# A change to a kernel

A Trainium2 kernel in Tile. Each change is traced through the code before it is run; then its result is given, and at the end why.

## The inputs

From the reference program:

~~~python
D_MODEL = 1024
BATCH = 1
SEQ = 2048
DEPTH = 1
DEC_BATCH = 8
DEC_SEQ = 1
PAST_LEN = 16384
PAGE_SIZE = 128
MIX_W = D_MODEL
GROUP_W = MIX_W // 2
RET_HEADS = 4
RET_DK = GROUP_W // RET_HEADS
RET_DV = GROUP_W // RET_HEADS
HG_HEADS = 4
HG_DK = GROUP_W // HG_HEADS
HG_DV = GROUP_W // HG_HEADS
N_IN_COLS = 8 * GROUP_W
CHUNK = 64
ROPE_BASE = 10000.0
NORM_EPS = 1e-6
kernel_name = "retention_hgrn2_parallel_heads_step"
_drawn_inputs = setup_inputs
def setup_inputs(seed: int = 0) -> dict:
    key = jax.random.key(seed)
    ks = jax.random.split(key, 12)
    f32 = jnp.float32
    return {
        "x_prompt": jax.random.normal(ks[0], (BATCH, SEQ, D_MODEL), f32),
        "x_sample": jax.random.normal(ks[1], (DEC_BATCH, DEC_SEQ, D_MODEL), f32),
        "state_ret": 0.3 * jax.random.normal(ks[2], (DEPTH, DEC_BATCH, RET_HEADS, RET_DK, RET_DV), f32),
        "state_hgrn": 0.3 * jax.random.normal(ks[3], (DEPTH, DEC_BATCH, HG_HEADS, HG_DK, HG_DV), f32),
        "norm_g": 1.0 + 0.01 * jax.random.normal(ks[4], (DEPTH, D_MODEL), f32),
        "w_in": jax.random.normal(ks[5], (DEPTH, D_MODEL, N_IN_COLS), f32) * D_MODEL ** -0.5,
        "ret_norm_g": 1.0 + 0.01 * jax.random.normal(ks[6], (DEPTH, GROUP_W), f32),
        "hg_norm_g": 1.0 + 0.01 * jax.random.normal(ks[7], (DEPTH, GROUP_W), f32),
        "hg_lb": 0.5 * jax.random.normal(ks[8], (DEPTH + 1, GROUP_W), f32),
        "w_out": jax.random.normal(ks[9], (DEPTH, 2 * GROUP_W, D_MODEL), f32) * (2 * GROUP_W) ** -0.5 * 0.5,
        "final_norm_g": 1.0 + 0.01 * jax.random.normal(ks[10], (D_MODEL,), f32),
    }
def setup_inputs(seed=0):
    import zlib
    import numpy as np
    out = dict(_drawn_inputs(seed))
    spreads = {}
    factors = {'norm_g': 11.37, 'ret_norm_g': 63.413, 'hg_norm_g': 62.221, 'final_norm_g': 33.311}
    for name, (base, spread) in spreads.items():
        noise = np.random.default_rng([zlib.crc32(name.encode()), seed]).standard_normal(out[name].shape)
        drawn = base * np.exp(spread * noise) if base else spread * noise
        out[name] = __import__('jax').numpy.asarray(drawn.astype(out[name].dtype))
    for name, factor in factors.items():
        out[name] = (out[name] * factor).astype(out[name].dtype)
    return out
~~~

## The kernel

This version passes the check below. Parts that the changes do not touch are left out, as marked.

~~~python
from contextlib import ExitStack
import numpy as np
import concourse.bass as bass
import concourse.tile as tile
from concourse import mybir
from concourse._compat import with_exitstack
from concourse.masks import make_identity
F32 = mybir.dt.float32
F32R = mybir.dt.float32r
U8 = mybir.dt.uint8
AF = mybir.ActivationFunctionType
ALU = mybir.AluOpType
# ... lines 13 to 18 left out
HALF = T // 2
# ... lines 20 to 34 left out
def step_kernel(ctx, tc, a, out):
# ... lines 36 to 40 left out
    wp = ctx.enter_context(tc.tile_pool(name="wp", bufs=3))
    rawp = ctx.enter_context(tc.tile_pool(name="rawp", bufs=6))
# ... lines 43 to 60 left out
    w_sums_dram = [
        {op: dr.tile([P, 4, GW], F32, tag=f"ws{n}{op}", name=f"ws{n}{op}") for op in ("T1", "T2", "T3", "T4")}
# ... lines 63 to 86 left out
    lbraw = packed("hg_lb").rearrange("p (h two) -> p h two", two=2)
# ... lines 88 to 99 left out
    def hi_lo(h, l, src):
        act.activation(h, src, AF.Copy)
        dve.tensor_tensor(l, src, h.bitcast(F32), op=ALU.subtract)
    def split(r, name):
        h = wp.tile([P, D], F32R, tag="wh", name=name + "h")
        l = wp.tile([P, D], F32R, tag="wl", name=name + "l")
        hi_lo(h, l, r)
# ... lines 107 to 124 left out
    def w_fetch():
        n = len(w_ready)
        w_raw[n] = rawp.tile([P, D], F32, tag="raw", name=f"wr{n}")
# ... lines 128 to 158 left out
        r = rawp.tile([P, 2, 512], F32, tag="raw", name=f"xr{blk}{kp}")
# ... lines 160 to 164 left out
    def x_split(blk, kp, r):
        xh, xl = x_cur[blk]
        kk = slice(2 * kp, 2 * kp + 2)
        hi_lo(xh[:, kk, :512], xl[:, kk, :512], r)
    V_ORDER = [4, 5, 6, 7, 2, 3, 0, 1]
    TOK = V_ORDER + [1, 2, 4, 5, 3, 6, 7, 0] + list(range(8))
    N_V = len(V_ORDER)
    vctx = ExitStack()
    vq = vctx.enter_context(tc.tile_pool(name="vq", bufs=1))
# ... lines 174 to 185 left out
    for op in ("T2", "T3", "T1", "B22", "T4"):
        Bop[op] = [vt.tile([P, 4, GW], F32R, tag=op + t, name=op + t) for t in "hl"]
    b12 = [[wp.tile([P, 2, GW], F32R, tag="w" + t, name=f"B12{t}{n}") for n in range(2)] for t in "hl"]
    def wv(op, k):
        if op == "B12":
            return [t[k // 2][:, k % 2] for t in b12]
        return [t[:, k] for t in Bop[op]]
    bank_n = [0]
    def bank(shape, name, at=None):
        if at is not None:
            return ((ps_pj, ps_lv, ps_o)[at]).tile(shape, F32, tag=("pj", "lv", "o")[at], name=name)
# ... lines 197 to 202 left out
        xr[i] = [rawp.tile([P, 4, 2 * P], F32, tag="raw", name=f"xr{i}{j}") for j in range(2)]
# ... lines 204 to 207 left out
            sraw[i] = [rawp.tile([P, 2, 4, P], F32, tag="raw", name=f"S{n}_{i}") for n in range(2)]
            for n, r in enumerate(sraw[i]):
                sp.dma_start(r, s_dram[p][n])
    def spooled(i):
        return i >= 2 * N_V or (i >= N_V and TOK[i] not in TOK[:2])
    def same(i):
        return 0 < i < len(TOK) and TOK[i] == TOK[i - 1]
    def slot(i):
        return (i - sum(same(n) for n in range(i + 1))) % 2
# ... lines 217 to 219 left out
        st[i, j] = [vq.tile([P, GW], F32, tag="xn", name=f"xn{c}{h}", bufs=2) for h in range(2)]
# ... lines 221 to 246 left out
    def tok_ops(i, held=None, mid=None):
        store = held.append if held is not None else lambda f: f()
        r0, r1 = xr[i]
        for j, r in enumerate((r0, r1)):
# ... lines 251 to 259 left out
            hi_lo(ablk[0][:, bb], ablk[1][:, bb], ra)
# ... lines 261 to 267 left out
        ta, tb = (rawp.tile([P, 2, 4, P], F32, tag="raw", name=f"S{n}_{i}") for n in range(2))
        s2, s3, s1, s4 = ta[:, 0], ta[:, 1], tb[:, 0], tb[:, 1]
        dve.tensor_tensor(s1, a21, a22, op=ALU.add)
        dve.tensor_tensor(s2, s1, a11, op=ALU.subtract)
        dve.tensor_tensor(s3, a11, a21, op=ALU.subtract)
        dve.tensor_tensor(s4, a12, s2, op=ALU.subtract)
# ... lines 274 to 292 left out
    PRODUCTS = [("A11", "B11"), ("A12", "B21"), ("S2", "T2"), ("S3", "T3"), ("S1", "T1"), ("S4", "B22"), ("A22", "T4")]
# ... lines 294 to 298 left out
    CHAIN = [("A11", "B11", "a"), ("A12", "B21", "b"), ("S2", "T2", "a"), ("S1", "T1", "c"),
             ("S3", "T3", "a"), ("S4", "B22", "c"), ("A22", "T4", "a")]
    CHAIN_LAST = [("A11", "B11", "a"), ("A12", "B21", "b"), ("S2", "T2", "a"), ("A22", "T4", "d"),
                  ("S3", "T3", "a"), ("S4", "B22", "e"), ("S1", "T1", "c")]
    def turn(dst, src, cs, name):
        x = src.rearrange("p (h two d) -> p h two d", two=2, d=64)
        y = dst.rearrange("p (h two d) -> p h two d", two=2, d=64)
        t1, t2 = (vq.tile([P, GW], F32, tag="xn", name=f"t{n}{name}", bufs=2) for n in range(2))
        u = t2.rearrange("p (h two d) -> p h two d", two=2, d=64)
# ... lines 308 to 319 left out
        rot[i] = vq.tile([P, 2, P], F32, tag="rot", name=f"rot{i}", bufs=2)
        sp.dma_start(rot[i], a["rot"][TOK[i]])
    rot = {}
    def v_pair(i, after):
        n_set = i // N_V
# ... lines 325 to 354 left out
        for n, (x, w, b) in enumerate(CHAIN_LAST if last else CHAIN):
            first = b not in banks
            if first:
                banks[b] = bank([P, GW], f"pv{i}{b}", 0 if b == "a" else 2 if b == "b" and n_set < 2 else 1)
            ps = banks[b]
            for k in range(4):
                three(ps, av(i, x, k), wv(w, k), first and k == 0, k == 3, not first)
                if k == 1:
                    for f in after.get(n - 0.5, ()):
                        f()
            if n == 0:
                keep("s1", ps)
            elif n == 1:
                emit(ca, 0, ps, "s1")
            elif n == 2:
                keep("u2", ps)
            elif last:
                if n == 4:
                    keep("u3", ps)
                    emit(ca + 1, 0, banks["d"], "u3")
                elif n == 5:
                    dve.tensor_tensor(box["u2"], box["u2"], ps, op=ALU.add)
                elif n == 6:
                    emit(ca + 1, 1, ps, "u3")
                    emit(ca, 1, ps, "u2")
            elif n == 3:
                keep("p5", ps)
            elif n == 4:
                emit(ca + 1, 1, ps, "p5")
            elif n == 5:
                emit(ca, 1, ps, "u2")
            else:
                emit(ca + 1, 0, ps, None)
            for f in after.get(n, ()):
                f()
    q_wait = []
    def q_flip():
        c, o = q_wait.pop(0)
        pt = ps_tr.tile([P, 4, P], F32, tag="tr", name=f"pqt{c}")
        for h in range(NH):
            pe.transpose(pt[:, h], o[:, h * P : (h + 1) * P], ident)
        t = vq.tile([P, GW], F32, tag="vo", name=f"qt{c}", bufs=3)
        act.activation(t, pt.rearrange("p a b -> p (a b)"), AF.Copy)
        sp.dma_start(qt_dram[c], t)
    x0r = {}
    def tok_load0(i, k0):
        tag = {0: "s1", 4: "u2", 2: "rv", 6: "vo"}[k0]
        r = vq.tile([P, GW], F32, tag=tag, name=f"x0r{i}{k0}", bufs=3 if tag == "vo" else 1)
        x0r[i, k0] = r.rearrange("p (k t) -> p k t", k=2)
        sp.dma_start(x0r[i, k0], a["x_t"][V_ORDER[i], :, k0 : k0 + 2])
    def x_split0(i, k):
        r = x0r[i, k - k % 2][:, k % 2].rearrange("p (o t) -> p o t", t=P)
        if k < 4:
            parts = [(*(t[:, 3 * i, k] for t in ablk), r[:, 0]), (*(t[:, k] for t in a21[i]), r[:, 1])]
        else:
            parts = [(*(t[:, 3 * i + 1 : 3 * i + 3, k % 4] for t in ablk), r)]
        for h, l, x in parts:
            act.activation(h, x, AF.Copy, scale=g_in[:, k : k + 1])
            dve.scalar_tensor_tensor(
                l, x, g_in[:, k : k + 1], h.bitcast(F32), op0=ALU.mult, op1=ALU.subtract
            )
    wr = {}
    def wv_load(k, cuts=1):
        pl, tag = {3: (wp, "wh"), 7: (wp, "wl")}.get(k, (rawp, "raw"))
        wr[k] = pl.tile([P, 2, GW], F32, tag=tag, name=f"wvr{k}")
        for j in range(cuts):
            n = 2 // cuts
            sp.dma_start(
                wr[k][:, j * n : (j + 1) * n],
                a["w_v"][k, :, j * n * GW : (j + 1) * n * GW].rearrange("p (g n) -> p g n", n=GW),
            )
    def wv_split(k):
        for ty in range(2):
            h, l = wv(f"B{k // 4 + 1}{ty + 1}", k % 4)
            hi_lo(h, l, wr[k][:, ty])
    def w_sums(r0, r1):
        b11, b12, b21, b22 = (r[:, g] if hasattr(r, "shape") else r[g] for r in (r0, r1) for g in range(2))
        dve.tensor_tensor(b11, b12, b11, op=ALU.subtract)
        dve.tensor_tensor(b12, b22, b12, op=ALU.subtract)
        dve.tensor_tensor(b22, b22, b11, op=ALU.subtract)
        dve.tensor_tensor(b21, b21, b22, op=ALU.subtract)
        return ("T2", b22), ("T3", b12), ("T1", b11), ("T4", b21)
    def wv_comb(k):
# ... lines 438 to 443 stand in the diff
                tags = (f"zh{j}", f"zl{j}") if k % 2 else ("rk", "rg")
                wr[kk] = [vq.tile([P, GW], F32, tag=t, name=f"wgr{n}{kk}{t}") for t in tags]
                for g, r in enumerate(wr[kk]):
                    sp.dma_start(r, a[f"w_{n}"][kk, :, g * GW : (g + 1) * GW])
            else:
                wr[kk] = rawp.tile([P, 2, GW], F32, tag="raw", name=f"wgr{n}{kk}")
                sp.dma_start(wr[kk].rearrange("p g n -> p (g n)"), a[f"w_{n}"][kk])
    pgd = {}
    def wg_decode(n, k):
        if n not in pgd:
            pgd[n] = ps_o.tile([P, 256], F32, tag="o", name=f"pgd{n}")
        for kk in (k, k + 4):
            halves = wr[kk] if isinstance(wr[kk], list) else [wr[kk][:, g] for g in range(2)]
            four(pgd[n], xs[:, kk], halves, kk == 0, kk == KT - 1)
    def wg_spool(n, k):
        for op, r in w_sums(wr[k], wr[k + 4]):
            sp.dma_start(w_sums_dram[n][op][:, k], r)
    def wg_decode_out(n):
        t, u = (vq.tile([NB, GW], F32, tag="vo", name=f"gd{n}{ty}", bufs=3) for ty in range(2))
        for ty, x in enumerate((t, u)):
            for m in range(2):
                j = 2 * ty + m
                act.activation(x[:, m * 256 : m * 256 + 256], pgd[n][32 * j : 32 * j + NB], AF.Copy)
        act.activation(u, u, AF.Silu)
        hd = NH * (n - 1)
        (act if n == 1 else sp).dma_start(dg_dram[hd : hd + NH].rearrange("u b d -> b u d"), u.rearrange("b (u d) -> b u d", d=P))
        r = vq.tile([NB, GW], F32, tag="rv", name=f"gdr{n}")
        rotd = vq.tile([NB, GW], F32, tag="rk", name=f"rotd{n}")[:, :P]
        sp.dma_start(rotd, a["rotd"])
        turn(r, t, rotd, f"d{n}")
        dec_rot[n] = r
    dec_rot = {}
    def wg_decode_turn(n):
        pt = ps_tr.tile([P, NH, NB], F32, tag="tr", name=f"pdr{n}")
        for h in range(NH):
            pe.transpose(pt[:, h], dec_rot[n][:, h * P : (h + 1) * P], ident[:NB, :NB])
        act.activation((None, dq, dk)[n][:, :NH], pt, AF.Copy)
    wg_raw = {}
    def wg_fetch(m, op):
        wg_raw[op] = []
        g_sums = w_sums_dram[m]
        if op not in g_sums:
            k0, c0 = 4 * (int(op[1]) - 1), GW * (int(op[2]) - 1)
        for n in range(2):
            if op in g_sums:
                kk = slice(2 * n, 2 * n + 2)
                r = Bop[op][1][:, kk].bitcast(F32)
                pool.dma_start(r, g_sums[op][:, kk])
            else:
                r = rawp.tile([P, 2, GW], F32, tag="raw", name=f"wg{m}{op}{n}")
                kk = slice(k0 + 2 * n, k0 + 2 * n + 2)
                sp.dma_start(r, a[f"w_{m}"][kk, :, c0 : c0 + GW].rearrange("k p n -> p k n"))
            wg_raw[op].append(r)
    def wg_split(op):
        h, l = Bop[op]
        for n, r in enumerate(wg_raw[op]):
            kk = slice(2 * n, 2 * n + 2)
            hi_lo(h[:, kk], l[:, kk], r)
    def decode_inputs():
        msd = sm.tile([NB, 2], F32, tag="msd", name="msd")
        for h in range(2):
            r = vq.tile([NB, GW], F32, tag="xn", name=f"xns{h}", bufs=2)
            sp.dma_start(r, a["x_sample"][:, h * GW : (h + 1) * GW])
            act.activation(r, r, AF.Square, accum_out=msd[:, h : h + 1])
        pool.tensor_tensor(msd[:, 0:1], msd[:, 0:1], msd[:, 1:2], op=ALU.add)
        rsqrt_mean(rsd[:, 1:2], msd[:, 0:1], D, EPS)
        pool.tensor_scalar(rsd[:, 0:1], rsd[:, 1:2], KSCALE, None, op0=ALU.mult)
    def four(ps, x, w, first, last):
        for j in range(4):
            ww = w[j // 2] if isinstance(w, list) else w[:, j // 2 * 512 : j // 2 * 512 + 512]
            pe.matmul(
                ps[32 * j : 32 * j + x.shape[1]], x, ww[:, j % 2 * 256 : j % 2 * 256 + 256], start=first, stop=last
            )
    pvd = []
    def decode_values(k):
        if not pvd:
            pvd.append(bank([P, 256], "pvd"))
        four(pvd[0], xs[:, k], wr[k].rearrange("p a b -> p (a b)"), k == 0, k == KT - 1)
    def decode_values_out():
        for ty in range(2):
            t = vq.tile([NB, GW], F32, tag="vo", name=f"vd{ty}", bufs=3)
            for n in range(2):
                j = 2 * ty + n
                act.activation(t[:, n * 256 : n * 256 + 256], pvd[0][32 * j : 32 * j + NB], AF.Copy)
            dve.tensor_scalar(t, t, rsd[:, ty : ty + 1], None, op0=ALU.mult)
            sp.dma_start(vd_dram[ty], t)
    def decode_spread():
        pt = ps_tr.tile([P, NB], F32, tag="tr", name="prsd")
        pe.transpose(pt, rsd[:, 1:2].to_broadcast([NB, P]), ident[:NB, :NB])
        rb = sm.tile([P, NB], F32, tag="rbd", name="rbd", bufs=1)
        act.activation(rb, pt, AF.Copy)
        dve.tensor_tensor(xs, xs, rb.unsqueeze(1).to_broadcast([P, KT, NB]), op=ALU.mult)
    def x_decode():
        xh1, xl1 = x_cur[1]
        hi_lo(xh1[:, :, 512:520], xl1[:, :, 512:520], xs)
    def plain_out(i, c, ty, ps):
        cc = 2 * V_ORDER[i] + c
        o = vq.tile([P, GW], F32, tag="vo", name=f"vp{cc}{ty}", bufs=3)
        act.activation(o, ps, AF.Copy, scale=rs_all[:, cc : cc + 1])
        v_out(0, cc, ty, o)
    def plain_k(i, ps, c, ty, k, first, last):
        three(ps, av(i, f"A{c + 1}{k // 4 + 1}", k % 4), wv(f"B{k // 4 + 1}{ty + 1}", k % 4), first, last)
    tok_load0(0, 0)
    wv_load(0, 2)
    tok_load0(0, 4)
    wv_load(4, 2)
    for k in (0, 4):
        x_split0(0, k)
        wv_split(k)
    wv_load(1)
    wv_load(5)
    for k in (1, 5):
        x_split0(0, k)
        wv_split(k)
    tok_load0(0, 2)
    tok_load0(0, 6)
    wv_load(2)
    wv_load(6)
    sp.dma_start(pk, a["pack"])
    dve.tensor_tensor(xs, xs, g_in.unsqueeze(2).to_broadcast([P, KT, NB]), op=ALU.mult)
    stats(0)
    wv_load(3)
    wv_load(7)
    for kk in (2, 3):
        for k in (kk, kk + 4):
            x_split0(0, k)
            wv_split(k)
    for k in (0, 4, 2, 6):
        tok_load0(1, k)
    stats(1)
    stats(2)
    decode_inputs()
    for k in range(KT):
        x_split0(1, k)
    pv0 = {(c, ty): bank([P, GW], f"pv0{c}{ty}") for c in range(2) for ty in range(2)}
    for kk in range(4):
        for k in (kk, kk + 4):
            for ty in range(2):
                for c in range(2):
                    plain_k(0, pv0[c, ty], c, ty, k, k == 0, k == KT - 1)
        if kk == 3:
            for k in range(KT):
                decode_values(k)
    for c in range(2):
        for ty in range(2):
            plain_out(0, c, ty, pv0[c, ty])
    wv_comb(0)
# ... lines 591 to 597 stand in the diff
            for k in range(KT):
                plain_k(1, ps, c, ty, k, k == 0, k == KT - 1)
            plain_out(1, c, ty, ps)
            if (c, ty) == (0, 0):
                spread(2)
                held = []
                stats_load(3, 0)
                stats_sum(3, 0)
                stats_load(3, 1)
                tok_ops(2, held, lambda: stats_sum(3, 1))
                stats_end(3)
                tok_load(3)
# ... lines 610 to 616 stand in the diff
    act.activation(lb1, lbd, AF.Sigmoid, scale=-1.0)
    dve.tensor_scalar(lb1, lb1, 0.5, None, op0=ALU.mult)
    dve.tensor_tensor(lb, lb, lb1, op=ALU.add)
    dve.tensor_scalar(lbd, lb1, -1.0, None, op0=ALU.mult)
    lm = vq.tile([P, GW], F32, tag="rv", name="lm")[:, : len(SMALL) * 16]
    sp.dma_start(lm, a["lmask"])
    dve.tensor_copy(lmask, lm)
    x_raw = {}
    rk, rb_of = {}, {}
    zz = {}
    def r_begin():
        for x, tag in (("kT", "zl0"), ("rA", "zh1"), ("rS", "zl1")):
            zz[x] = vq.tile([P, GW], F32, tag=tag, name=x)
    heads = [slice(h * P, (h + 1) * P) for h in range(NH)]
    def r_load(c, x):
        pl, tag = (rawp, "raw") if (c, x) == (2 * N_V - 1, "g") else (vq, "r" + x)
        rb_of[c, x] = pl.tile([P, GW], F32, tag=tag, name=f"r{x}{c}")
        src = qt_dram[c] if x == "q" else vg_dram["vg".index(x)][c // CH]["vg".index(x)][c % CH]
        sp.dma_start(rb_of[c, x], src)
    def r_flip(c):
        pt = ps_tr.tile([P, 4, P], F32, tag="tr", name=f"pkt{c}")
        for h, cc in enumerate(heads):
            pe.transpose(pt[:, h], rk[c][:, cc], ident)
        act.activation(zz["kT"], pt.rearrange("p a b -> p (a b)"), AF.Copy)
        for h, cc in enumerate(heads):
            act.activation(rk[c][:, cc], rk[c][:, cc], AF.Copy, scale=gkd[:, h : h + 1])
    def r_score(c):
        pa = ps_o.tile([P, 4, P], F32, tag="o", name=f"par{c}")
        for h, cc in enumerate(heads):
            pe.matmul(pa[:, h], zz["kT"][:, cc], rb_of[c, "q"][:, cc], start=True, stop=True)
        for h, cc in enumerate(heads):
            dve.scalar_tensor_tensor(zz["rA"][:, cc], pa[:, h], gk[:, h : h + 1], causal, op0=ALU.mult, op1=ALU.mult)
    def r_update(c):
        pu = ps_o.tile([P, 4, P], F32, tag="o", name=f"pur{c}")
        for h, cc in enumerate(heads):
            pe.matmul(pu[:, h], rk[c][:, cc], rb_of[c, "v"][:, cc], start=True, stop=True)
        rb_of[c, "u"] = pu
    def r_out(c):
        po = ps_o.tile([P, 4, P], F32, tag="o", name=f"por{c}")
        for h, cc in enumerate(heads):
            pe.matmul(po[:, h], zz["rA"][:, cc], rb_of[c, "v"][:, cc], start=True, stop=c == 0)
            if c:
                pe.matmul(po[:, h], rb_of[c, "q"][:, cc], zz["rS"][:, cc], start=False, stop=True)
        pu = rb_of[c, "u"]
        for h, cc in enumerate(heads):
            if c:
                dve.scalar_tensor_tensor(zz["rS"][:, cc], zz["rS"][:, cc], GAMMA[h] ** P, pu[:, h], op0=ALU.mult, op1=ALU.add)
            else:
                dve.tensor_copy(zz["rS"][:, cc], pu[:, h])
        if c < 2 * N_V - 1:
            o = vq.tile([P, GW], F32, tag="vo", name=f"obr{c}", bufs=3)
        else:
            o = rawp.tile([P, GW], F32, tag="raw", name=f"obr{c}")
        ms = sm.tile([P, 4], F32, tag="oms", name=f"omr{c}")
        for h, cc in enumerate(heads):
            act.activation(o[:, cc], po[:, h], AF.Square, scale=P ** -0.5, accum_out=ms[:, h : h + 1])
        pool.tensor_tensor(ms, ms, epsg, op=ALU.add)
        pool.tensor_tensor(ms, ms, mhalf[:, :4], op=ALU.pow)
        rb_of[c, "o"] = o, po, ms
        if c < 2 * N_V - 1:
            r_norm(c)
    def r_norm(c):
        o, po, ms = rb_of[c, "o"]
        for h, cc in enumerate(heads):
            dve.scalar_tensor_tensor(
                o[:, cc], po[:, h], ms[:, h : h + 1], rb_of[c, "g"][:, cc], op0=ALU.mult, op1=ALU.mult
            )
    def r_turn(c):
        o = rb_of[c, "o"][0]
        pt = ps_tr.tile([P, 4, P], F32, tag="tr", name=f"potr{c}")
        for h, cc in enumerate(heads):
            pe.transpose(pt[:, h], o[:, cc], ident)
        for h, cc in enumerate(heads):
            act.activation(o[:, cc], pt[:, h], AF.Copy, scale=ng[:, h : h + 1])
        pool.dma_start(
            o_dram[:NH, :, c * P : (c + 1) * P].rearrange("h d t -> d h t"), o.rearrange("p (h t) -> p h t", t=P)
        )
    def r_last():
        sf = rawp.tile([P, GW], F32, tag="raw", name="sf")
        for h, cc in enumerate(heads):
# ... lines 697 to 700 left out
    def r_steps(p):
        ca, cb = 2 * p, 2 * p - 1
        cb = min(cb, 2 * N_V - 1)
        at = {}
        def put(n, *f):
            at.setdefault(n, []).extend(f)
        if p == N_V:
# ... lines 708 to 721 left out
        if p < N_V:
# ... lines 723 to 726 left out
            put(5 if 0 < p < N_V - 1 else 4.5 + d, lambda: r_score(ca), lambda: r_update(ca))
            if p:
                put(6, lambda: r_out(ca), lambda: r_load(ca + 1, "q"), lambda: r_load(ca + 1, "v"))
        if p == N_V - 1:
            put(6, lambda: r_flip(ca + 1))
        return at
# ... lines 733 to 735 left out
        S = rawp.tile([P, NB, P], F32, tag="raw", name=f"dS{hd}")
        vb = rawp.tile([P, NB, P], F32, tag="raw", name=f"dv{hd}")
        sp.dma_start(S, (a["state_ret"], a["state_hgrn"])[ty][0, :, h].rearrange("b d v -> d b v"))
        sp.dma_start(vb, vd_dram[ty, :, h * P : (h + 1) * P].partition_broadcast(P))
        dec["l", hd] = (S, vb)
    def d_mul(hd, n):
        ty, h = divmod(hd, NH)
        S, vb = dec["l", hd]
        if n == 0:
            kd = dk[:, hd].unsqueeze(2).to_broadcast([P, NB, P])
            dve.tensor_tensor(vb, vb, kd, op=ALU.mult)
        elif ty == 1:
            fd = df[:, hd].unsqueeze(2).to_broadcast([P, NB, P])
            dve.tensor_tensor(S, S, fd, op=ALU.mult)
    def d_add(hd):
        ty, h = divmod(hd, NH)
        S, vb = dec["l", hd]
        if ty == 0:
            dve.scalar_tensor_tensor(S, S, GAMMA[h], vb, op0=ALU.mult, op1=ALU.add)
        else:
            dve.tensor_tensor(S, S, vb, op=ALU.add)
    def d_pad(ty):
        if ty:
            x = pools["up"].tile([P, NH, 32], F32, tag="dqp", name="dqp")
        else:
            x = sm.tile([P, NH, 32], F32, tag="old", name="dqr", bufs=1)
        dve.tensor_copy(x[:, :, 8:32], zero.unsqueeze(1).to_broadcast([P, NH, 24]))
        dve.tensor_copy(x[:, :, 0:8], dq[:, ty * NH : ty * NH + NH])
        dec["q", ty] = x
    def d_mm(hd):
        S, vb = dec["l", hd]
        ty, h = divmod(hd, NH)
        q = pool if ty else sp
        sp.dma_start(out[("new_ret_sample", "new_hgrn_sample")[ty]][0, :, h].rearrange("b d v -> d b v"), S)
        if ty:
            e = pools["tp"].tile([P, 512], F32, tag="tmp", name=f"de{hd}")
            pt = ps_o.tile([P, 256], F32, tag="o", name=f"pd{hd}")
        else:
            e = vq.tile([P, GW], F32, tag="xn", name=f"de{hd}", bufs=2)
            pt = ps_tr.tile([P, 256], F32, tag="tr", name=f"pd{hd}")
        four(pt, dec["q", ty][:, h], S.rearrange("p b d -> p (b d)"), True, True)
        act.activation(e[:, :256], pt, AF.Copy)
        for i in range(2):
            q.dma_start(d_dram[hd, i::2], e[i : i + 103 : 34, i * P : i * P + P])
    wo_dram = {t: dr.tile([P, n, D], F32, tag=f"wo_{t}", name=f"wo_{t}") for t, n in (("h", 4), ("l", 4), ("l1", 2))}
    wo_pre = {}
    def wo_part(n):
        return (n // 2 + 6 if n < 4 else n // 2 - 2), slice(n % 2 * GW, n % 2 * GW + GW)
    def wo_pre_load(n):
        k, cc = wo_part(n)
        wo_pre[n] = [vq.tile([P, GW], F32R, tag=f"z{t}{n % 2}", name=f"wop{t}{n}") for t in "hl"]
        sp.dma_start(wo_pre[n][1].bitcast(F32), a["w_out"][k * P : (k + 1) * P, cc])
    def wo_pre_split(n):
        h, l = wo_pre[n]
        hi_lo(h, l, l.bitcast(F32))
    def wo_pre_store(n):
        k, cc = wo_part(n)
        for t, x in zip("hl", wo_pre[n]):
            if n >= 4:
                sp.dma_start(wo_dram[t][:, k, cc], x.bitcast(F32))
            elif t == "l":
                sp.dma_start(wo_dram["l1"][:, k - 6, cc], x.bitcast(F32))
    n_tok = len(TOK)
    SPLIT_AT = 3
    for i in range(2, n_tok):
        after = {n: [] for n in range(7)}
        m, j = i // N_V + 1, i % N_V
        if N_V <= i < 2 * N_V:
            after[3.5 if i > N_V + 1 else 4.5 if i > N_V else 5.5] = [q_flip]
        if N_V < i <= 2 * N_V:
            after.setdefault(2.5 if i < N_V + 3 else 1.5 if i < 2 * N_V else 2, []).append(q_flip)
        if i in (N_V, 2 * N_V):
            after[4 if i == N_V else 1] += [lambda m=i // N_V: wg_decode_turn(m)]
        if i == 2 * N_V:
            r_begin()
        if i >= 2 * N_V:
            for n, f in r_steps(i - 2 * N_V).items():
                after.setdefault(n, []).extend(f)
        if same(i + 1):
            for op in ("S1", "S2", "S3", "S4"):
                sop[i + 1, op] = sop[i, op]
        elif i + 1 < n_tok:
# ... lines 818 to 830 stand in the diff
        if i + 2 < N_V:
            after[1] += [lambda i=i: behind(lambda: stats_sum(i + 2, 0)), lambda i=i: stats_load(i + 2, 1)]
            after[4] += [lambda i=i: behind(lambda: stats_sum(i + 2, 1)), lambda i=i: stats_end(i + 2)]
            if i + 3 < N_V:
                after[5] += [lambda i=i: stats_load(i + 3, 0)]
        if N_V <= i + 1 < n_tok:
            after[4] += [lambda i=i: rot_load(i + 1)]
        if i == 2:
            after[3] += [lambda: behind(decode_values_out)]
            after[2] += [decode_spread]
        if m < 3:
            if 2 <= j < 6:
                if m == 1:
                    if j == 2:
                        after[1] = [lambda m=m: behind(lambda: wg_load(m, 0))] + after[1]
                    if j < 5:
                        after[5] += [lambda m=m, k=j - 1: behind(lambda: wg_load(m, k))]
                else:
                    after[0] += [lambda m=m, k=j - 2: wg_load(m, k)]
                after[6 if m == 1 else 4] += [lambda m=m, k=j - 2: wg_decode(m, k), lambda m=m, k=j - 2: wg_spool(m, k)]
            if j == 7:
                after[0] += [lambda m=m: behind(lambda: wg_decode_out(m))]
                for n, (_, op, _) in enumerate(CHAIN):
                    if m == 1 and op == "B11":
                        continue
                    at = {"B21": 0, "B22": 3}.get(op, n) if m == 1 else n
                    after[at] = [lambda m=m, op=op: wg_fetch(m, op)] + after[at]
            if j == 6 and m == 1:
                after[1] += [lambda m=m: behind(lambda: wg_fetch(m, "B11"))]
        if i >= N_V - 1 and j in (7, 0) and i < n_tok - 1:
            for n, (_, op, _) in enumerate(CHAIN):
                if (n + SPLIT_AT) // 7 == (j + 1) % N_V:
                    after.setdefault(3 if n == 6 else 0.5 if n == 5 else (n + SPLIT_AT) % 7, []).append(
                        lambda op=op: behind(lambda: wg_split(op))
                    )
        if i == 2 * N_V + 2:
            after[0] += [lambda: d_pad(0)]
        hd = i - 2 * N_V - 2
        if 0 <= hd < NH:
            if hd == 1:
                after[3] += [lambda: behind(lambda: d_load(1))]
            else:
                after[2] += [lambda hd=hd: d_load(hd)]
        if 0 < hd < NH:
            after[5] += [lambda hd=hd: behind(lambda: d_mul(hd, 0))]
            after[6] += [lambda hd=hd: behind(lambda: d_add(hd))]
        if hd == 1:
            after[1] += [lambda: behind(lambda: d_mul(0, 0))]
            after[2] += [lambda: behind(lambda: d_add(0))]
        if 0 < hd <= NH:
            after[1 if hd > 1 else 3] += [lambda hd=hd: d_mm(hd - 1)]
        if N_V <= i < 2 * N_V:
            for n in range(12):
                for f, d in ((lambda n: behind(lambda: wo_pre_load(n)), 0), (lambda n: behind(lambda: wo_pre_split(n)), 2), (lambda n: behind(lambda: wo_pre_store(n)), 4)):
                    g = 7 + 4 * n + d
                    if g // 7 == i - N_V:
                        after[g % 7] += [lambda f=f, n=n: f(n)]
        if i == n_tok - 1:
            after[0] += [w_load]
            after[0] += [lambda: x_alloc(0), lambda: x_raw.update({(0, kp): x_load(0, kp) for kp in range(4)})]
            for kp, at in enumerate((1.5, 2.5, 3.5, 7)):
                if at > 6:
                    continue
                after.setdefault(at, [])
                after[at] += [lambda kp=kp: behind(lambda: x_split(0, kp, x_raw[0, kp]))]
            after[4] += [w_fetch]
        v_pair(i, after)
    ectx = ExitStack()
    rctx = ExitStack()
    pools = {}
    def scan_pools():
        vctx.close()
        pools["ep"] = ectx.enter_context(tc.tile_pool(name="ep", bufs=1, side="right"))
        pools["vp"] = ctx.enter_context(tc.tile_pool(name="vp", bufs=12))
        pools["tp"] = ctx.enter_context(tc.tile_pool(name="tp", bufs=4))
        up = pools["up"] = rctx.enter_context(tc.tile_pool(name="up", bufs=1))
        pools["A"] = up.tile([P, CH, P], F32, tag="Ah", name="Ah")
        dve.memset(pools["A"], 0.0)
        pools["S"] = [up.tile([P, P], F32, tag=f"S{u}", name=f"S{u}") for u in range(NH)]
    SEGS = {
# ... lines 911 to 1052 left out
    def hgrn_rec(half, h, u):
# ... lines 1054 to 1062 left out
        def views(b):
            return (
                qt.rearrange("p (n two b) -> p n two b", two=2, b=b),
                k[:, :HALF].rearrange("p (n two b) -> p n two b", two=2, b=b),
            )
        def spans(li):
            if li == 0:
                return f[:, :HALF]
            at = HALF - (HALF >> (li - 1))
            return box["fp"][:, at : at + (HALF >> li)]
        def products():
            box["fp"] = pools["ep"].tile([P, HALF], F32, tag="fp", name=f"fp{name}")
            for li in range(len(LEVELS)):
                two = spans(li).rearrange("p (n two) -> p n two", two=2)
                dve.tensor_tensor(spans(li + 1), two[:, :, 0], two[:, :, 1], op=ALU.mult)
            box["dec"] = sm.tile([P, CH], F32, tag="dec", name=f"dec{name}")
            dve.tensor_copy(box["dec"], spans(len(LEVELS)))
        def update(li):
# ... lines 1081 to 1083 left out
            two = spans(li).rearrange("p (n two) -> p n two", two=2)
            dve.tensor_tensor(
                kv[:, :, 0, :], kv[:, :, 0, :], two[:, :, 1:2].to_broadcast([P, nb, b]), op=ALU.mult
            )
            dve.tensor_tensor(
                qv[:, :, 1, :], qv[:, :, 1, :], two[:, :, 0:1].to_broadcast([P, nb, b]), op=ALU.mult
# ... lines 1090 to 1099 left out
        def small(dst, li, ss=None):
            b = LEVELS[li]
            m = 32 // (2 * b)
            for c in range(CH):
                for i in range(4):
                    at = c * P + 32 * i
                    if ss is None:
                        kk = k[:, at : at + 32]
                        n0 = (c * 4 + i) * m
                        qq = views(b)[0][:, n0 : n0 + m, 1, :]
                    else:
                        kk = ss[:, 512 + at : 512 + at + 32]
                        qq = ss[:, at // 2 : at // 2 + 16]
                    pe.matmul(dst[32 * i : 32 * i + 32, c], kk, qq, start=True, stop=True)
        def put(src, li):
# ... lines 1115 to 1117 left out
            dve.copy_predicated(
                box["Ab"].rearrange("p c (n two b) -> p c n two b", two=2, b=b)[:, :, :, 1, :],
# ... lines 1120 to 1122 left out
        def scores0():
# ... lines 1124 to 1133 left out
            put(pa[:, :, 1].rearrange("p c (n two b) -> p c n two b", two=2, b=1)[:, :, :, 1, :], 0)
# ... lines 1135 to 1144 left out
        def scores3():
            pl = ps_lv.tile([P, CH // 2, 96], F32, tag="lv", name=f"pl{name}5")
            ss = box["kept"]
            for n in range(CH // 2):
                for g in range(4):
                    i, e = divmod(g, 2)
                    at = (2 * n + e) * P + 64 * i
                    pe.matmul(
                        pl[32 * g : 32 * g + 32, n, 0:32], ss[:, 512 + at : 512 + at + 32],
                        ss[:, at // 2 : at // 2 + 32], start=True, stop=True,
                    )
            for n in range(CH // 2):
                for g in range(4):
                    e, j = divmod(g, 2)
                    at = (2 * n + e) * P
                    pe.matmul(
                        pl[32 * g : 32 * g + 32, n, 32:96], k[:, at + 32 * j : at + 32 * j + 32],
                        qt[:, at + 64 : at + P], start=True, stop=True,
# ... lines 1163 to 1200 left out
        traw[k] = [rawp.tile([P, 2, GW], F32, tag="raw", name=f"wot{k}{n}") for n in range(3)]
# ... lines 1202 to 1205 left out
    def t_sum(k, n):
        ra, rb, t = traw[k]
        if n == 0:
            dve.tensor_tensor(t[:, 1], rb[:, 1], ra[:, 1], op=ALU.subtract)
        elif n == 1:
            dve.tensor_tensor(ra[:, 1], ra[:, 1], ra[:, 0], op=ALU.subtract)
        elif n == 2:
            dve.tensor_tensor(t[:, 0], rb[:, 1], ra[:, 1], op=ALU.subtract)
        else:
            dve.tensor_tensor(ra[:, 0], t[:, 0], rb[:, 0], op=ALU.subtract)
# ... lines 1216 to 1246 left out
        wd[k] = rawp.tile([P, D], F32, tag="raw", name=f"wd{k}")
        before = next(i for i in reversed(nc.cur_bb.bb.instructions) if i.engine == sp.engine)
# ... lines 1249 to 1271 left out
    for hd, at in zip(range(NH, 2 * NH), (5.1, 5.45, 6.1, 6.45)):
        steps = [d_load, lambda hd: d_mul(hd, 0), lambda hd: d_mul(hd, 1), d_add]
        for f, d in zip(steps, (0, 0.1, 0.17, 0.24)):
            side_at.append((at + d, lambda f=f, hd=hd: f(hd)))
    for k, at in enumerate((0.35, 1.35, 2.35, 4.35)):
        steps = [t_load_raw] + [lambda k, n=n: t_sum(k, n) for n in range(4)]
        steps += [t_spool, t_keep, t_store]
        for f, d in zip(steps, (0, 0.12, 0.18, 0.24, 0.3, 0.4, 0.42, 0.54)):
            side_at.append((at + d, lambda f=f, k=k: f(k)))
    side_at.sort(key=lambda t: t[0])
    def side_steps(i):
        return [(at - i, f) for at, f in side_at if i <= at < i + 1]
# ... lines 1284 to 1290 left out
    def merge(fill, *recs):
        rec = sorted((t for r in recs for t in r), key=lambda t: t[0])
        total = sum(w for w, _ in fill)
        at, n = 0.0, 0
        for w, s in fill:
            while n < len(rec) and rec[n][0] * total <= at:
# ... lines 1297 to 1299 left out
            at += w
# ... lines 1301 to 1331 left out
        raw = {}
# ... lines 1333 to 1340 left out
    def wo_steps(i):
# ... lines 1342 to 1344 left out
        raw = {}
# ... lines 1346 to 1349 left out
            raw[j] = rawp.tile([P, D], F32, tag="raw", name=f"wor{4 * i + j}")
            sp.dma_start(raw[j], a["w_out"][(4 * i + j) * P : (4 * i + j + 1) * P, :])
        def part(j):
# ... lines 1353 to 1355 left out
            if j < 2:
                dve.tensor_tensor(ol[:, j], r, oh[:, j].bitcast(F32), op=ALU.subtract)
# ... lines 1358 to 1365 left out
        oc_raw[c] = rawp.tile([P, 8, P], F32, tag="raw", name=f"or{c}")
# ... lines 1367 to 1379 left out
    levels, rest, late = [], [], []
    tail = r_steps(N_V)
    tail_f = [lambda n=n: [f() for f in tail[n]] for n in sorted(tail)]
    for i in range(len(order)):
        fill, u = unit(i)
        fill = place(fill, [(at, lambda f=f: behind(f)) for at, f in side_steps(i)])
        if i == 0:
# ... lines 1387 to 1403 left out
            r_norm(2 * N_V - 1)
            fill.insert(8, (0, tail_f.pop(0)))
        merge(fill, levels, late)
        late = rest
# ... lines 1408 to 1412 left out
    def topv(op, k):
        if op in ("T1", "T2"):
            return [t[k] for t in (t1 if op == "T1" else t2)]
        return [t[:, k] for t in Top[op]]
    def t4_load():
        for x, t in zip("hl", Top["T4"]):
            sp.dma_start(t.bitcast(F32), t_dram[x][:, 0])
    def t3_load():
        sp.dma_start(Top["T3"][1].bitcast(F32), t_dram["r"][:, 1])
    def t3_split(n):
        kk = slice(2 * n, 2 * n + 2)
        h, l = (t[:, kk] for t in Top["T3"])
        hi_lo(h, l, l.bitcast(F32))
# ... lines 1426 to 1430 left out
    def t2_split(n):
        hi_lo(t2[0][n], t2[1][n], t2[1][n].bitcast(F32))
    def y_load(x_src, n, name):
        y = rawp.tile([P, D], F32, tag="raw", name=f"y{name}")
# ... lines 1435 to 1483 left out
        oraw[i] = [rawp.tile([P, 8, P], F32, tag="raw", name=f"or{c}") for c in (2 * i, 2 * i + 1)]
# ... lines 1485 to 1495 left out
    def op_s12(i):
        a11, a12, a21, a22 = op_views(i)
        ta, tb = (rawp.tile([P, 2, 4, P], F32, tag="raw", name=f"oS{n}_{i}") for n in range(2))
        osum[i] = (ta, tb)
        dve.tensor_tensor(tb[:, 0], a21, a22, op=ALU.add)
        dve.tensor_tensor(ta[:, 0], tb[:, 0], a11, op=ALU.subtract)
    def op_s34(i):
        a11, a12, a21, a22 = op_views(i)
        ta, tb = osum[i]
        dve.tensor_tensor(ta[:, 1], a11, a21, op=ALU.subtract)
        dve.tensor_tensor(tb[:, 1], a12, ta[:, 0], op=ALU.subtract)
    def op_pair(i, src, n0, n1, pl=None):
# ... lines 1508 to 1510 left out
        else:
            h, l = (pl.tile([P, D], F32R, tag="q" + t, name=f"op{i}{n0}{t}", bufs=2) for t in "hl")
            hi_lo(h, l, src)
# ... lines 1514 to 1521 left out
    def op_a22(i):
        h, l = (pools["tp"].tile([P, GW], F32R, tag=t, name=f"op{i}A22{t}", bufs=2) for t in ("ks", "ob"))
        hi_lo(h, l, op_views(i)[3].rearrange("p a b -> p (a b)"))
# ... lines 1525 to 1559 left out
    def o_pair(i, after):
# ... lines 1561 to 1568 left out
        for step, n in enumerate((0, 1, 2, 4, 5, 3, 6) if last else (0, 1, 2, 4, 5, 6, 3)):
# ... lines 1570 to 1606 left out
            else:
                dve.tensor_tensor(xb[:, lo], xb[:, lo], ps, op=ALU.subtract)
# ... lines 1609 to 1616 left out
    Top["T4"] = [w[:, :, GW:] for w in wo[0]]
# ... lines 1618 to 1630 left out
    merge(fill, [(0.57 * at, f) for at, f in levels], [(0.57 * at, f) for at, f in late], [(0.55 + 0.5 * at, f) for at, f in rest])
# ... lines 1632 to 1634 left out
    for x in "hl":
        t1.append([
            pools["vp"].tile([P, GW], F32R, tag="v", name=f"oT1{x}{n}") if x == "h"
            else oe.tile([P, GW], F32R, tag=f"T1{x}{n}", name=f"oT1{x}{n}") for n in range(4)
# ... lines 1639 to 1642 left out
    Top["T3"] = [op.tile([P, 4, GW], F32R, tag="T3" + t, name="oT3" + t) for t in "hl"]
# ... lines 1644 to 1660 left out
        after = {}
# ... lines 1662 to 1751 left out
~~~

## The check

Each version is built for the chip and then run in the instruction-level simulator with its race detector on. The run must end, and the outputs must be finite and agree with the reference within bounds. A version can fail by a data race, a semaphore race, a deadlock, NaN or inf, wrong values, a read of memory that it has not written, or a refusal by the build. The simulator fills memory that was never written with NaN and refuses most reads of bytes that still belong to an earlier tile. Tile gives a tile its slot at its first write; tiles of one tag take their slots in the order in which the code first writes them, while other ready work may be reordered; a deadlock over slots is found when the kernel is built. The race detector takes semaphore waits and drains, with what follows from them, as order. Queue order serves between TensorE's matmuls and transposes, except in the row-tile case below; on another engine it does not order a compute instruction's write after an earlier compute instruction's read, whatever the distance. It also counts as data races, when nothing orders them, two engines on one PSUM bank and 32-partition quadrant, reads included; two matmuls from different row tiles of one tiling mode into one bank and quadrant; and two Pool instructions in which different Q7 cores both read or both write the same 16 partitions, the cores being counted from each operand's start partition. A wait on an engine's compute instruction covers its earlier compute instructions. Most reads of SBUF or PSUM bytes last written under another tensor's name are refused, padding included.

## Change 1, to the kernel above

~~~diff
--- before.py
+++ after.py
@@ -438,6 +438,19 @@
         for op, r in w_sums(wr[k], wr[k + 4]):
             h, l = wv(op, k)
             hi_lo(h, l, r)
+    def wv_comb_two(k):
+        b11, b12, b21, b22 = (r[:, g] for r in (wr[k], wr[k + 4]) for g in range(2))
+        dve.tensor_tensor(b11, b12, b11, op=ALU.subtract)
+        dve.tensor_tensor(b12, b22, b12, op=ALU.subtract)
+        dve.tensor_tensor(b22, b22, b11, op=ALU.subtract)
+        hi_lo(*wv("T2", k), b22)
+        def one():
+            hi_lo(*wv("T1", k), b11)
+        def two():
+            hi_lo(*wv("T3", k), b12)
+            dve.tensor_tensor(b21, b21, b22, op=ALU.subtract)
+            hi_lo(*wv("T4", k), b21)
+        return one, two
     def wg_load(n, k):
         for j, kk in enumerate((k, k + 4)):
             if n == 1 and (j or k % 2):
@@ -591,7 +604,7 @@
     wv_comb(1)
     tok_load(2)
     wv_comb(2)
-    wv_comb(3)
+    comb_t1, comb_t34 = wv_comb_two(3)
     for ty in (1, 0):
         for c in range(2):
             ps = bank([P, GW], f"pv1{c}{ty}")
@@ -610,7 +623,9 @@
                 for f in held:
                     f()
                 s_split(2, 0)
+                comb_t1()
     s_split(2, 1)
+    comb_t34()
     stats_load(4, 0)
     dve.tensor_tensor(lbd, lbraw[:, :, 0], lbraw[:, :, 1], op=ALU.subtract)
     act.activation(lb, lbd, AF.Sigmoid)
@@ -818,13 +833,13 @@
             if not spooled(i + 1):
                 after[1] += [lambda i=i: spread(i + 1)]
             tied = behind if i >= N_V - 1 else lambda f: f()
-            late = 2 if same(i) else 0
+            late = 2 if same(i) else 1 if i == 2 else 0
             after[2 + late] += [
                 lambda i=i, t=tied: t(lambda: tok_ops(i + 1)), lambda i=i, t=tied: t(lambda: s_split(i + 1, 0))
             ]
             after[4 + late // 2] += [lambda i=i, t=tied: t(lambda: s_split(i + 1, 1))]
         if i + 2 < n_tok and not same(i + 2):
-            at = 5 if i % N_V > 2 else 2
+            at = 5 if i % N_V > 2 else 3 if i == 2 else 2
             if same(i + 1):
                 at = 6
             after[at] += [lambda i=i: tok_load(i + 2)]
~~~

### Trace

1. The hunks in diff order.
 - Hunk 1 adds `wv_comb_two(k)`. It touches `wr[k]`, `wr[k + 4]` and column k of T1, T2, T3 and T4 in `Bop`.
 - Hunk 2 replaces `wv_comb(3)` with `comb_t1, comb_t34 = wv_comb_two(3)`. The raw tiles are `wvr3` (wp, tag "wh") and `wvr7` (wp, tag "wl").
 - Hunk 3 calls `comb_t1()` after `s_split(2, 0)` inside the `(0, 0)` branch, and `comb_t34()` after `s_split(2, 1)`.
 - Hunk 4 sets `late` to 1 at i = 2, and moves `tok_load(4)` from key 2 to key 3. It touches rawp tag "raw" and the A and S operands of pair 3.

2. Arithmetic of hunk 1. `w_sums` gives b11' = b12 - b11, b12' = b22 - b12, b22' = b22 - b11', b21' = b21 - b22'. The new code runs the first three at once and the fourth in `two`. Does a deferred read meet a changed value? After the call b11, b12 and b22 are not written again. b21 still holds its raw value until `dve.tensor_tensor(b21, b21, b22, op=ALU.subtract)`, and b22 then holds b22'. The mapping T2 = b22, T3 = b12, T1 = b11, T4 = b21 is the same as the return of `w_sums`. Values agree exactly.

3. Shapes and engines. Each `r[:, g]` is [128, 512] fp32 in SBUF. `wv("T1", 3)` returns two views `t[:, 3]` of a [P, 4, GW] tile, so `hi_lo(*..., b11)` receives h, l and src. ACT copies and DVE subtracts, all in SBUF, as `wv_comb` does for k = 0, 1, 2. Nothing new for either engine.

4. Are the views taken from `wr` still right when the closures run? `b11, b12, b21, b22` are bound at the call. `wg_load(1, 0)` first rebinds `wr[0]` and `wr[4]` inside i = 2, and `wr[3]` and `wr[7]` are rebound later still. The closures hold the old tiles, so rebinding does no harm.

5. Earlier readers of the raw tiles. `wv_split(3)` and `wv_split(7)` read them before the combination, and `decode_values(k)` reads `wr[3]` and `wr[7]` at kk = 3. The first three DVE writes stay after those reads in code order, and the fourth moves later. Tile tracks the write-after-read on each of these tiles and places the semaphores.

6. Slots of wp. `bufs=3`, tag "wh": `wvr3`, `B12h0`, `B12h1`, which is three tiles in three slots, and "wl" likewise with `wvr7`. The raw tiles now live until `comb_t34()`. Is a fourth "wh" or "wl" tile first written before that point, which would wait for a release issued behind it? The printed allocations of those tags are `split`, `b12` and `wv_load`. `split` serves `s_split` and the `w_load` work placed at i = n_tok - 1, among others. `tok_ops(2)` takes "raw" tiles for its sums. Apart from the two `s_split(2, ·)` calls, no printed line needs the slot in the window. The bodies of `s_split` and `spread` are left out.

7. Completeness of column 3. The first trip of `for ty in (1, 0)` is (c, ty) = (0, 1), then (1, 1), then (0, 0), where `comb_t1()` runs once. After the fourth trip (1, 0) comes `comb_t34()`. The plain products in this loop read `wv(f"B..")`, never a T operand. The first T read is in `v_pair(2)`: T2 at n = 2, T1 at n = 3, T3 at n = 4, T4 at n = 6. All four columns 3 are written by then in code order, and the dependency carries the wait. Columns 0 to 2 come from `wv_comb`. The question of stale weights closes here.

8. Hunk 4 at i = 2. `same(3)` is false (TOK[3] = 7, TOK[2] = 6), so the branch is entered. Before, key 2 held `tok_ops(3)`, `s_split(3, 0)`; now key 3 does. `after[4 + late // 2]` stays 4, since 1 // 2 = 0, so `s_split(3, 1)` follows both. Key 3 exists in `after = {n: [] for n in range(7)}`. For i = 10 and onward the test `i == 2` fails, so those trips keep their keys.

9. Order of "raw" tiles with six slots. Before: `wgr1` for kk = 0 at key 1, sums of pair 3 at key 2, xr[4] at key 2. Now: `wgr1` at key 1, sums at key 3, then xr[4] at key 3, since `tok_load` is appended after `tok_ops`. `wg_load(1, 1)` at key 5 uses vq tags only (k odd). The sequence of first writes is unchanged.

10. Count of those slots. Live are xr[3] (2), `wgr1` (1), sums (2), making 5, and xr[4] needs 2. One is free, and the second comes from xr[3], whose readers in `tok_ops(3)` are issued first. The S2 sums and xr[2] are released by `s_split(2, ·)` and by `tok_ops(2)` with its held stores, all before i = 2. No circular wait follows.

11. Operands of pair 3. `slot(3)` is 1 and `slot(2)` is 0, so `tok_ops(3)` fills the other half of `ablk`, last read by the plain products of pair 1. Writing it one step later only moves it further past those reads. Could it come too late for a read? `v_pair(3)` starts after all keys of i = 2, so A and S operands are issued before it. `spread(3)` stays at key 1, ahead of `tok_ops(3)`, as before.

12. Neighbours at key 3. `decode_values_out` is appended after the moved work, so its ACT copies of `pvd` now follow the splits of pair 3. The bank "c" for n = 3 is allocated ahead of key 3 in both versions, and the moved work allocates no PSUM tile, so PSUM tile order is unchanged. The splits wait on xr[3], loaded in the plain loop, and on released slots. Neither depends on `pvd` in the printed lines. On ACT the Trainium skill gives a strict FIFO, and every wait here points to earlier work.

13. Weighing. The arithmetic is identical, code order covers every read, and tag order is unchanged for "raw". The riskiest new access is the late read and write of `wvr7` in `two`, closed by `comb_t34()` standing ahead of `v_pair(2)`. The residual risk is a slot cycle through the unprinted body of `s_split`. The forecast is a pass.

Verdict before the run: it passes the check (chance of passing: 88 in 100).

### Result

The version passed the check.

## Why change 1 passed

A near version deadlocked:

~~~text
DeadlockException: Deadlock detected!
Tile rot10_2132 (needed by I-2133, InstDMACopy from kernel.py::321) is waiting for a slot of tag 'rot' of pool 'vq' (bufs=2); all of that tag's slots are held by rot8_1783, rot9_1949.
Tile S0_3_880 (needed by I-884, InstTensorTensor from kernel.py::272) is waiting for a slot of tag 'raw' of pool 'rawp' (bufs=6); all of that tag's slots are held by S1_3_881, wgr10_810, xr30_712, xr31_713, xr40_842, xr41_843.
Tile xn60_942 (needed by I-944, InstDMACopy from kernel.py::222) is waiting for a slot of tag 'xn' of pool 'vq' (bufs=2); all of that tag's slots are held by xn50_824, xn51_825.
[cut]
~~~

From that version to this one:

~~~diff
--- before.py
+++ after.py
@@ -840,5 +840,5 @@
             after[4 + late // 2] += [lambda i=i, t=tied: t(lambda: s_split(i + 1, 1))]
         if i + 2 < n_tok and not same(i + 2):
-            at = 5 if i % N_V > 2 else 2
+            at = 5 if i % N_V > 2 else 3 if i == 2 else 2
             if same(i + 1):
                 at = 6
~~~

The place most easily broken is tag "raw", `bufs=6`, in `i = 2`. With `late` at 1, the sums of `tok_ops(3)` stand at key 3. `at = 5 if i % N_V > 2 else 3 if i == 2 else 2` puts `tok_load(4)` at key 3 too, and it is appended after them. The first writes are then `wgr10`, the two sums and `xr40`, `xr41`. With `xr30` and `xr31` held, the sums make five of six. `xr40` takes the sixth, and `xr41` waits for a tile whose readers are already written ahead of it.

The near version left `tok_load(4)` at key 2. The `xr4` pair came first and made five, and `S1_3` (target of `dve.tensor_tensor(s1, a21, a22, op=ALU.add)`) was the sixth. The message lists exactly those holders while `S0_3`, needed by `s3`, waits. The `xr3` tiles cannot be freed before the later sums that read them; that the a-views lie in them is likely, as their lines are left out. The `rot` and `xn` waits are likely consequences.

The deciding rule, slots in order of first write and a slot cycle found at build, comes from the check's text. The moved combination holds because `comb_t34()` precedes `v_pair(2)`, the first reader of the T operands. Nothing here was run on a chip.

The trace in hindsight. Steps 9 and 10 decided it: the order `wgr1`, sums, `xr[4]`, and 2 + 1 + 2 = 5 of six slots, recounted and right. The near version's message confirms the count by showing the other order full at six.

Step 12 is false in "now follow the splits of pair 3": `decode_values_out` at key 3 follows `tok_ops(3)` and `s_split(3, 0)`, while `s_split(3, 1)` stays at key 4. The conclusion is unaffected.

Steps 6, 10 and 12 leaned on left-out bodies: `s_split`, `spread`, the interior of `tok_ops`, and `behind`. The pass settles the open doubt of step 13, a slot cycle through `s_split`, for this build.

To carry over. When work that allocates from a shared tag is moved to a later key, list the first writes of that tag around it and count slots: a prefetch left ahead of the moved tiles can hold the slots that the release of older tiles depends on.
